# A change to a kernel

A Trainium2 kernel in raw Bass. Each change is traced through the code before it is run; then its result is given, and at the end why.

## The inputs

From the reference program:

~~~python
D_MODEL = 1024
BATCH = 1
SEQ = 256
DEPTH = 1
N_MEM = 256
D_MIX = D_MODEL
HEAD_DIM = 64
NSA_HEADS = 8
NSA_KV_HEADS = 2
NSA_WIDTH = NSA_HEADS * HEAD_DIM
NSA_KV_WIDTH = NSA_KV_HEADS * HEAD_DIM
CONV_WIDTH = D_MIX - NSA_WIDTH
CONV_K = 3
CMP_LEN = 32
CMP_STRIDE = 16
CMP_HIDDEN = 256
SEL_LEN = 64
N_SEL = 16
WINDOW = 512
Q_BLK = 128
ROPE_THETA = 10000.0
XATTN_HEADS = 4
XATTN_HEAD_DIM = D_MODEL // XATTN_HEADS
N_EXPERTS = 32
TOP_K = 4
D_FF = D_MODEL
SWIGLU_LIMIT = 7.0
SWIGLU_ALPHA = 1.702
MOE_BLK = 128
RMS_EPS = 1e-5
NEG_INF = -1e30
FORCED = 1e30
IN_SIZES = (NSA_WIDTH, NSA_KV_WIDTH, NSA_KV_WIDTH, NSA_KV_WIDTH, NSA_KV_WIDTH, NSA_KV_WIDTH, NSA_KV_WIDTH, 3 * NSA_HEADS, CONV_WIDTH, CONV_WIDTH, CONV_WIDTH)
IN_COLS = NSA_WIDTH + 6 * NSA_KV_WIDTH + 3 * NSA_HEADS + 3 * CONV_WIDTH
kernel_name = 'hymba_nsa_shortconv_moe_block'
~~~

The reference program's inputs, by name, type and shape:

~~~text
x: float32 [1, 256, 1024]
mem: float32 [1, 256, 1024]
positions: int32 [1, 256]
g_mix_norm: float32 [1, 1024]
w_mix_in: float32 [1, 1024, 2840]
cmp_pos_k: float32 [1, 32, 64]
cmp_pos_v: float32 [1, 32, 64]
cmp_w1_k: float32 [1, 2048, 256]
cmp_b1_k: float32 [1, 256]
cmp_w2_k: float32 [1, 256, 64]
cmp_w1_v: float32 [1, 2048, 256]
cmp_b1_v: float32 [1, 256]
cmp_w2_v: float32 [1, 256, 64]
conv_w: float32 [1, 3, 512]
g_nsa_out: float32 [1, 512]
g_conv_out: float32 [1, 512]
w_mix_out: float32 [1, 1024, 1024]
g_xattn_norm: float32 [1, 1024]
g_mem_norm: float32 [1, 1024]
w_xq: float32 [1, 1024, 1024]
w_xkv: float32 [1, 1024, 2048]
w_xo: float32 [1, 1024, 1024]
g_moe_norm: float32 [1, 1024]
w_router: float32 [1, 1024, 32]
b_router: float32 [1, 32]
w_gate_up: float32 [1, 32, 1024, 2048]
b_gate_up: float32 [1, 32, 2048]
w_down: float32 [1, 32, 1024, 1024]
b_down: float32 [1, 32, 1024]
g_final: float32 [1024]
~~~

## The kernel

This version passes the check below. Parts that the changes do not touch are left out, as marked.

~~~python
import math
import numpy as np
import concourse.bass as bass
from concourse import mybir
from contextlib import ExitStack
F32 = mybir.dt.float32
F32R = mybir.dt.float32r
BF16 = mybir.dt.bfloat16
I32 = mybir.dt.int32
ALU = mybir.AluOpType
ACT = mybir.ActivationFunctionType
AX = mybir.AxisListType.X
P = 128
BANK = 512
D = 1024
S = 256
T = S // P
KC = D // P
HD = 64
G, J = 2, 4
# ... lines 21 to 24 left out
NCMP, CSTR, CLEN, CHID = 15, 16, 32, 256
MC = CLEN * HD // P
XH, XD = 4, 256
E = 32
FF = 1024
LIM, ALPHA = 7.0, 1.702
SLOTS = 64
ROUNDS = S // SLOTS
RING = 11
# ... lines 34 to 42 left out
R_MIX, R_XA, R_MEM, R_MOE, R_NSA, R_CNV, R_B1, R_CW, R_POS, R_END, R_XG = 0, 8, 16, 24, 32, 36, 40, 44, 56, 88, 88
def links(eng, default):
    count = {}
    def link(ins, sem=None):
        sem = default if sem is None else sem
        key = id(sem)
        count[key] = count.get(key, 0) + 1
        ins.then_inc(sem, 1)
        eng.wait_ge(sem, count[key])
    return link
def trunk(nc, x, mem, positions, g_mix_norm, w_mix_in, cmp_pos_k, cmp_pos_v, cmp_w1_k, cmp_b1_k,
# ... lines 54 to 57 left out
    with ctx:
# ... lines 59 to 71 left out
        XM = sb("XM", [P, 4096])
        MK = sb("MK", [P, 2048 + SMALL])
        convT = sb("convT", [P, CC, S])
        A = sb("A", [P, 8192])
        H = sb("H", [P, T, D])
        XMT = sb("XMT", [P, 4096])
        QK = sb("QK", [P, 4096])
        for part, whole in ((QK_p, QK), (R_p, R), (XM_p, XM), (MK_p, MK), (convT_p, convT), (A_p, A), (H_p, H), (XMT_p, XMT)):
            assert nc.lookup_mloc(part).addr == nc.lookup_mloc(whole).addr
        XS_p, MV_p = XM_p[:, 0:2048], XM_p[:, 2048:4096]
        XS = XM[:, 0:2048].rearrange("p (t n) -> p t n", t=T)
        KT = XM[:, 2048:4096].rearrange("p (k n) -> p k n", k=KC)
        mkf = MK[:, 0:2048]
# ... lines 85 to 88 left out
        ROW_AT = [(R, R_p, kc * ROWC) for kc in range(6)] + [(R, R_p, 22528), (A, A_p, ROWB * ROWC)]
# ... lines 90 to 113 left out
        prm = sb("prm", [P, R_END + KC])
        ones = sb("ones", [P, 1])
        eps = sb("eps", [P, 1])
        ss = sb("ss", [P, 4])
        rst = sb("rst", [P, 4])
# ... lines 119 to 125 left out
        QA, KA = QK[:, 0:2048], QK[:, 2048:4096]
# ... lines 127 to 132 left out
        qT = QA[:, 1024:2048].rearrange("p (j n) -> p j n", j=J)
# ... lines 134 to 179 left out
        UNITS_X, UNITS_V, UNITS, UNITS_O = 3 * KC, 5 * KC, 7 * KC, 9 * KC
# ... lines 181 to 212 left out
        U_FIRST = 2
        U_AT = {0: 6, 1: 3, 2: 5, 3: 4, 4: 4, 5: 4, 6: 4}
        U_AHEAD = 5
        KV_AFTER = {0: 0, 2: 2, 4: 4, 6: 6}
# ... lines 217 to 221 left out
        h_hi = XMT_p[:, 0:2048].rearrange("p (k n) -> p k n", k=KC)
        h_lo = XMT_p[:, 2048:4096].rearrange("p (k n) -> p k n", k=KC)
# ... lines 224 to 230 stand in the diff
        b_raw = convT[:].rearrange("p c n -> p (c n)")[:, 0:BD]
        b_dense = XMT[:, 2048:2048 + 3 * BD // 2].bitcast(BF16).rearrange("p (k n) -> p k n", k=3)
        b_prt = A[0:96, 4096:4096 + BW // 2].bitcast(BF16)
        gcl, ucl, sgm, hmf, orow = (A[:, 5632 + 512 * i:6144 + 512 * i] for i in range(5))
# ... lines 235 to 241 stand in the diff
        xgT = cvf[:, 0:512].rearrange("p (m n) -> p m n", m=KC)
        selT = cvf[:, 512:768]
        selx = cvf[:, 768:896].rearrange("p (t n) -> p t n", t=T)
# ... lines 245 to 249 left out
        bdiff = cvf[0:96, 896:960]
        bsel = cvf[0:96, 960:992].bitcast(BF16)
        lead = cvf[0:96, 992:992 + E]
        rtf = A[:, 7680:8192]
        rank = rtf[:, 0:SLOTS]
        lg = rtf[:, 64:128].rearrange("p (t e) -> p t e", t=T)
        gt = rtf[:, 128:192].rearrange("p (t e) -> p t e", t=T)
        eq = rtf[:, 192:256].rearrange("p (t e) -> p t e", t=T)
        cum = rtf[:, 256:320].rearrange("p (t e) -> p t e", t=T)
        gex = rtf[:, 320:384].rearrange("p (t e) -> p t e", t=T)
        top = rtf[:, 384:400].rearrange("p (t e) -> p t e", t=T)
        need, gsum, gneg = rtf[:, 400:402], rtf[:, 402:404], rtf[:, 404:406]
# ... lines 262 to 267 stand in the diff
        flg = sb("flg", [1, ROUNDS], I32)
        tri = cvf[:, 256:384]
# ... lines 270 to 276 left out
        ps = ctx.enter_context(nc.psum_tensor("ps", [P, 8 * BANK], F32))
        def bank(i, n=1):
            return ps[:, i * BANK:(i + n) * BANK]
        G_BANK, U_BANK, O_BANK, X_BANK, Y_BANK = 0, 1, 2, 3, 4
# ... lines 281 to 291 left out
        ld_bias, act_part = sem("ld_bias"), sem("act_part")
# ... lines 293 to 295 left out
        pool_moe = sem("pool_moe")
# ... lines 297 to 319 left out
        pe_two, dve_two, act_two = sem("pe_two"), sem("dve_two"), sem("act_two")
        act_sp, dve_sp = sem("act_sp"), sem("dve_sp")
        act_rt, dve_rt = sem("act_rt"), sem("dve_rt")
        pe_s2, dve_m2, act_e2, dve_sum2 = sem("pe_s2"), sem("dve_m2"), sem("act_e2"), sem("dve_sum2")
        pe_xo, dve_h2 = sem("pe_xo"), sem("dve_h2")
        pe_lg, dve_ng, act_gx, dve_g, pe_cnt, dve_flg = (sem("pe_lg"), sem("dve_ng"), sem("act_gx"), sem("dve_g"),
                                                        sem("pe_cnt"), sem("dve_flg"))
        arrived = [sem(f"arrived{i}") for i in range(RING)]
        freed = sem("freed")
        m_selx, m_selg, m_bsel, m_gath, m_xg = sem("m_selx"), sem("m_selg"), sem("m_bsel"), sem("m_gath"), sem("m_xg")
# ... lines 330 to 332 left out
        m_y, m_xr, m_xT = sem("m_y"), sem("m_xr"), sem("m_xT")
# ... lines 334 to 345 left out
        CNV_GROUP = [(0, 2), (0, 2), (1, 3), (1, 3), (1, 3), (2, 3), (2, 3), (2, 3)]
        TWO = {x: n + 1 for n, x in enumerate([
# ... lines 348 to 353 stand in the diff
        A_EXP, B_EXP = E - 2, E - 1
        G_EXP = A_EXP - 2 * RING
# ... lines 356 to 363 left out
        def ring_slot(k, j):
            return fill_no(k, j) % RING
# ... lines 366 to 374 left out
        with nc.Block() as block:
            @block.sync
            def _(sp):
# ... lines 378 to 422 left out
                def fill(e, j, slot):
                    if j < GU_FILLS:
                        src = w_gate_up[0, e, j * 2 * P:(j + 1) * 2 * P, :].rearrange("o (p c) n -> p (o c n)", c=2)
                    else:
                        f = (j - GU_FILLS) * 4 * P
                        src = w_down[0, e, f:f + 4 * P, :].rearrange("o (p c) n -> p (o c n)", c=4)
                    return sp.dma_start(ring[slot], src)
                def fill_half(n, h):
                    k, j = STREAM[n]
                    c = slice(h, h + 1) if j < GU_FILLS else slice(2 * h, 2 * h + 2)
                    if j < GU_FILLS:
                        src = w_gate_up[0, k:k + 1, j * 2 * P:(j + 1) * 2 * P, :].rearrange("o (p c) n -> p (o c) n", c=2)
                    else:
                        f = (j - GU_FILLS) * 4 * P
                        src = w_down[0, k:k + 1, f:f + 4 * P, :].rearrange("o (p c) n -> p (o c) n", c=4)
# ... lines 438 to 440 left out
                for n, (k, j) in enumerate(STREAM):
                    if n == FILLS * G_EXP + 2:
                        sp.wait_ge(dve_flg, 1)
                        more = sp.value_load(flg[0:1, 1:2], min_val=0, max_val=1)
                        with sp.If(more > 0):
                            with sp.Fori(0, ROUNDS - 1) as r:
                                on = sp.value_load(flg[0:1, bass.ds(r + 1, 1)], min_val=0, max_val=1)
                                with sp.If(on > 0):
                                    with sp.Fori(0, E) as e:
                                        for i in range(FILLS):
                                            sp.wait_ge(g_freed, r * (E * FILLS) + e * FILLS + i + 1)
# ... lines 452 to 457 stand in the diff
                    if n == 5:
                        sp.wait_ge(pe_s2, T)
# ... lines 460 to 474 stand in the diff
                        for h in range(2):
# ... lines 476 to 481 stand in the diff
                        fill_half(n, 0)
# ... lines 483 to 503 left out
            def _(pool):
# ... lines 505 to 544 left out
                link(nc.gpsimd.iota(iot.rearrange("p (s n) -> p s n", s=2), pattern=[[0, 2], [1, SLOTS]], base=0,
                                    channel_multiplier=0, allow_small_or_imprecise_dtypes=True), pool_moe)
# ... lines 547 to 552 left out
                link(nc.gpsimd.iota(rank, pattern=[[1, SLOTS]], base=1, channel_multiplier=0,
                                    allow_small_or_imprecise_dtypes=True), pool_moe)
                link(nc.gpsimd.iota(koff, pattern=[[-SLOTS, ROUNDS]], base=-1, channel_multiplier=0,
                                    allow_small_or_imprecise_dtypes=True), pool_moe)
# ... lines 557 to 562 stand in the diff
                def root(t, src, junk):
                    link(nc.scalar.activation(junk, src, ACT.Square, accum_out=ss[:, t:t + 1]))
                    return nc.scalar.activation(rst[:, t:t + 1], ss[:, t:t + 1], ACT.Sqrt, bias=eps[:], scale=1.0 / D)
# ... lines 566 to 568 left out
                def x_high(b):
# ... lines 570 to 572 left out
                    for a in range(2):
                        c = 2 * b + a
                        nc.scalar.activation(x_hi[:, c, :], bank(3 + 4 * (b % 2))[:, a * S:(a + 1) * S], ACT.Copy,
                                             scale=gmx[:, c:c + 1]).then_inc(act_xhi, 1)
                def row_high(kc):
# ... lines 578 to 580 left out
                    base, _, at = ROW_AT[kc]
# ... lines 582 to 693 left out
                def kv_out(i):
                    q, t = i // T, i % T
                    act.wait_ge(pe_unit, (q + 4) * KC)
                    dst = MV if q < 2 else k_rows
                    nc.scalar.activation(dst[:, t, (q % 2) * BANK:(q % 2 + 1) * BANK], bank(UNIT_BANKS[3 + q][t]), ACT.Copy,
                                         scale=rst[:, 2 + t:3 + t]).then_inc(act_kv, 1)
# ... lines 700 to 737 left out
                def o_high(t):
                    act.wait_ge(pe_pv, t + 1)
                    o = bank(7 if t == 0 else 3).rearrange("p (j n) -> p j n", j=J)
                    for j in range(J):
                        nc.scalar.activation(mix_hi[0][:, j, t * P:(t + 1) * P], o[:, j, :], ACT.Copy,
                                             scale=prm[:, R_NSA + j:R_NSA + j + 1]).then_inc(act_thi, 1)
# ... lines 744 to 749 left out
                for n in range(T * J):
# ... lines 751 to 754 left out
                        pt_out(n - 1)
# ... lines 756 to 761 stand in the diff
                            hidden_exp()
# ... lines 763 to 765 left out
                    if n == 3:
# ... lines 767 to 773 stand in the diff
                        weight_high(i)
                        i += 1
                act.wait_ge(pe_ss, 1)
                nc.scalar.activation(gsr[:, 0:2], bank(3)[:, 0:2], ACT.Sqrt, bias=eps[:], scale=1.0 / CONVW).then_inc(act_sst, 1)
# ... lines 778 to 785 left out
                nc.scalar.activation(gsr[:, 2:4], bank(2)[:, 0:2], ACT.Sqrt, bias=eps[:], scale=1.0 / NSA).then_inc(act_sst, 1)
                def second(what, t, b, dst, scale=None):
                    act.wait_ge(pe_two, TWO[what, t])
                    nc.scalar.activation(dst, bank(b), ACT.Copy, scale=1.0 if scale is None else scale).then_inc(act_two, 1)
                def split_high(what, t, dst):
# ... lines 791 to 802 stand in the diff
                    unit_high(u)
                for t in range(T):
                    act.wait_ge(dve_h1, T + t + 1)
                    root(t, H[:, t, :], sq_junk[t]).then_inc(act_rt, 1)
# ... lines 807 to 810 left out
                act.wait_ge(dve_rt, 1)
# ... lines 812 to 823 left out
                def pv_second(t):
                    act.wait_ge(pe_two, TWO["pv", t])
                    act.wait_ge(dve_sum2, t + 1)
                    for h in (2, 3):
                        ins = nc.scalar.activation(XS[:, t, h * XD:(h + 1) * XD], bank(4 * t + 3)[:, (h - 2) * XD:(h - 1) * XD],
# ... lines 829 to 845 left out
                nc.scalar.copy(b_dense[:, 2, :], b_raw).then_inc(act_part, 1)
                pv_second(1)
                for u in range(UNITS_O + 6, UNITS_O + 8):
                    unit_high(u)
# ... lines 850 to 870 stand in the diff
                    act.wait_ge(freed, FILLS * (k + 1))
                    nc.scalar.copy(orow, bank(O_BANK)).then_inc(m_o, 1)
# ... lines 873 to 876 left out
                with act.If(more > 0):
                    with act.Fori(0, ROUNDS - 1) as r:
                        on = act.value_load(flg[0:1, bass.ds(r + 1, 1)], min_val=0, max_val=1)
                        with act.If(on > 0):
                            with act.Fori(0, E) as e:
                                act.wait_ge(g_gath, r * (2 * E) + e * 2 + 1)
                                nc.scalar.copy(hmf, bank(X_BANK)).then_inc(g_sg, 1)
                                act.wait_ge(g_gcl, r * E + e + 1)
                                nc.scalar.activation(sgm, gcl, ACT.Sigmoid, scale=ALPHA).then_inc(g_sg, 1)
                                act.wait_ge(g_tr, r * E + e + 1)
                                nc.scalar.copy(hmf, bank(O_BANK)).then_inc(g_hT, 1)
                                act.wait_ge(g_freed, r * (E * FILLS) + e * FILLS + FILLS + SPARE)
                                nc.scalar.copy(orow, bank(O_BANK)).then_inc(g_o, 1)
                for k in range(G_EXP, A_EXP):
# ... lines 891 to 897 stand in the diff
                act.wait_ge(m_gcl, B_EXP + 1)
                nc.scalar.activation(sgm, gcl, ACT.Sigmoid, scale=ALPHA).then_inc(m_sg, 1)
                link(nc.scalar.activation(rst[:, 2:3], eps[:], ACT.Sqrt))
                act.wait_ge(m_tr, B_EXP + 1)
                nc.scalar.copy(sgm, bank(X_BANK)).then_inc(m_hT, 1)
                act.wait_ge(freed, DN_A)
                nc.scalar.copy(orow, bank(O_BANK)).then_inc(m_o, 1)
                act.wait_ge(freed, FILLS * E)
                nc.scalar.copy(orow_b, bank(U_BANK)).then_inc(m_o, 1)
# ... lines 907 to 912 left out
            def _(dve):
# ... lines 914 to 931 left out
                def unit_low(u):
                    dve.wait_ge(act_uhi, u + 1)
                    if UNITS <= u < UNITS_O:
                        V.scalar_tensor_tensor(low(u), raw(u), prm[:, R_XA + u % KC:R_XA + u % KC + 1], high(u),
                                               ALU.mult, ALU.subtract).then_inc(dve_ulo, 1)
                    else:
                        V.tensor_tensor(low(u), raw(u), high(u), ALU.subtract).then_inc(dve_ulo, 1)
# ... lines 939 to 1192 left out
                for u in range(UNITS, UNITS + 2):
                    unit_low(u)
                o_low(1)
                for u in range(UNITS + 2, UNITS + 4):
# ... lines 1197 to 1207 stand in the diff
                def reciprocal_root(t, i):
                    dve.wait_ge(act_rt, T * i + t + 1)
                    link(V.reciprocal(rst[:, t:t + 1], rst[:, t:t + 1]), dve_rt)
                def first_half(x, t):
                    return x[:, t, 0:4, :].rearrange("p c n -> p (c n)")
                def split_low(what, t, high, low):
                    for h in range(2):
                        dve.wait_ge(act_sp, SPLIT[what, t] + h + 1)
# ... lines 1216 to 1248 left out
                def pv_first(t):
# ... lines 1250 to 1253 left out
                    V.tensor_tensor(XS[:, t, 0:BANK].rearrange("p (h n) -> p h n", h=2),
                                    bank(4 * t + 2).rearrange("p (h n) -> p h n", h=2),
                                    csm[:, XH * t:XH * t + 2].unsqueeze(2).to_broadcast([P, 2, XD]), ALU.mult
                                    ).then_inc(dve_two, 1)
                first("pT", 0, 0, P2T[:, 0, 0:2].rearrange("p h m n -> p (h m n)"))
                max2(1)
                for u in range(UNITS_O, UNITS_O + 3):
                    unit_low(u)
                pv_first(0)
                first("pT", 1, 4, P2T[:, 1, 0:2].rearrange("p h m n -> p (h m n)"))
# ... lines 1264 to 1284 stand in the diff
                    link(V.tensor_scalar(eq[:, t, :], lg[:, t, :], fourth, None, ALU.is_equal))
                    V.tensor_tensor_scan(cum[:, t, :], eq[:, t, :], zer, -4.0, ALU.add, ALU.add)
                    link(V.tensor_reduce(need[:, t:t + 1], gt[:, t, :], AX, ALU.add, negate=True))
                    link(V.scalar_tensor_tensor(eq[:, t, :], cum[:, t, :], need[:, t:t + 1], eq[:, t, :], ALU.is_le, ALU.mult))
                    link(V.tensor_tensor(gt[:, t, :], gt[:, t, :], eq[:, t, :], ALU.add), dve_g)
                    link(V.tensor_scalar(gneg[:, t:t + 1], top[:, t, 0:1], -1.0, None, ALU.mult), dve_ng)
                token_rows(0, 0)
# ... lines 1292 to 1307 stand in the diff
                                         koff.unsqueeze(2).to_broadcast([P, ROUNDS, E]), ALU.add))
                def build_selx(dst, c):
# ... lines 1310 to 1312 left out
                def build_selg(dst, c, e):
                    for t in range(T):
                        yield V.tensor_scalar(dst[:, t, :], iot, keys[:, t, c], gtab[:, t, e], ALU.is_equal, ALU.mult)
                def xg_out(dst):
                    return V.tensor_tensor(dst, bank(U_BANK).rearrange("p (m n) -> p m n", m=KC),
# ... lines 1318 to 1338 stand in the diff
                    link(ins, m_selg)
                dve.wait_ge(pe_cnt, T + 1)
# ... lines 1341 to 1344 left out
                def expert(k):
# ... lines 1346 to 1350 left out
                    V.scalar_tensor_tensor(ucl, ucl, 1.0, gcl, ALU.add, ALU.mult).then_inc(m_swi, 1)
                    dve.wait_ge(m_swi, 2 * k + 2)
# ... lines 1353 to 1359 stand in the diff
                    if k + 2 < E:
                        for ins in build_selx(selx, col(k + 2)):
                            ins.then_inc(m_selx, 1)
                    if k + 1 < E:
                        for ins in build_selg(selg, col(k + 1), col(k + 1)):
                            ins.then_inc(m_selg, 1)
                        dve.wait_ge(m_bias, k + 1)
                        V.tensor_scalar(bsel, bdiff, float(k + 1), None, ALU.is_equal).then_inc(m_bsel, 1)
# ... lines 1368 to 1402 left out
                def swiglu(k):
# ... lines 1404 to 1407 left out
                    V.scalar_tensor_tensor(ucl, ucl, 1.0, gcl, ALU.add, ALU.mult).then_inc(m_swi, 1)
                    dve.wait_ge(m_swi, 2 * k + 2)
                    dve.wait_ge(m_sg, k + 1)
# ... lines 1411 to 1417 stand in the diff
                dve.wait_ge(m_sgT, A_EXP + 1)
                V.tensor_copy(selT, bank(G_BANK)[:, 0:S]).then_inc(m_sTc, 1)
                for ins in build_selg(selg, col(B_EXP), col(B_EXP)):
                    ins.then_inc(m_selg, 1)
                dve.wait_ge(freed, GU_B)
                swiglu(B_EXP)
                dve.wait_ge(m_sgT, B_EXP + 1)
# ... lines 1425 to 1434 left out
            def _(pe):
                mm = nc.tensor.matmul
                def tr(dst, src):
                    k = src.shape[0]
                    return nc.tensor.transpose(dst, src, ident[0:k, 0:k])
                def keep_warm(n, b=0):
                    for _ in range(n):
                        mm(bank(b)[:, 0:P], ident[:], ident[:], start=True, stop=True)
# ... lines 1443 to 1736 left out
                def eight_transposes(what, t, src):
                    for c in range(KC):
                        last = tr(bank(4 * t + c // 4)[:, (c % 4) * P:(c % 4 + 1) * P], src[:, c * P:(c + 1) * P])
                    last.then_inc(pe_two, 1)
                def ready(what, t):
                    pe.wait_ge(dve_two, EVICT[what, t])
                    pe.wait_ge(act_two, EVICT[what, t])
# ... lines 1744 to 1753 left out
                def half_rows(t, n, chunks=range(KC)):
                    for c in chunks:
# ... lines 1756 to 1762 stand in the diff
                            last.then_inc(pe_unit, 1)
                    return last
# ... lines 1765 to 1770 left out
                query_rows(0, 1).then_inc(pe_two, 1)
# ... lines 1772 to 1794 left out
                def pv2(t):
# ... lines 1796 to 1800 left out
                    last.then_inc(pe_two, 1)
# ... lines 1802 to 1807 left out
                half_rows(0, 0, range(4))
                ready("pv", 1)
# ... lines 1810 to 1853 stand in the diff
                            last = mm(bank(X_BANK)[s * SLOTS:(s + 1) * SLOTS, :], sel[:, t, :], H[:, t, s * BANK:(s + 1) * BANK],
                                      start=(t == 0), stop=(t == 1), skip_group_check=True)
                    return last
                def gather_transposes():
                    rows = hmf.rearrange("p (a n c) -> p a c n", a=2, c=2)
                    for a in range(2):
# ... lines 1860 to 1869 stand in the diff
                        for b, at in ((G_BANK, 0), (U_BANK, FF)):
# ... lines 1871 to 1893 left out
                def scatter(t, selT=selT, orow=orow):
                    for s in range(2):
# ... lines 1896 to 1907 stand in the diff
                    scatter(0)
                    scatter(1).then_inc(m_y, 1)
                def expert(k):
                    pe.wait_ge(m_bsel, k + 1)
# ... lines 1912 to 1920 stand in the diff
                        pe.wait_ge(m_selx, T * (k + 2))
                        gather(selx).then_inc(m_gath, 1)
                    if k == 0:
                        pe.wait_ge(dve_flg, 1)
                    elif k != G_EXP:
                        if k == 1:
# ... lines 1927 to 1933 stand in the diff
                    h_transposes().then_inc(m_tr, 1)
# ... lines 1935 to 1937 left out
                    bias(O_BANK, 2 * FF, bsel).then_inc(m_bias, 1)
                    for i in range(FILLS - GU_FILLS):
                        j = GU_FILLS + i
                        pe.wait_ge(arrived[ring_slot(k, j)], ring_at(k, j))
# ... lines 1942 to 1950 left out
                with pe.If(more > 0):
# ... lines 1952 to 1979 left out
                    mm(bank(G_BANK)[:, 0:P], ident[:], ident[:], start=True, stop=True).then_inc(g_done, 1)
# ... lines 1981 to 1983 left out
                def gate_up_all(k):
# ... lines 1985 to 1991 stand in the diff
                        gate_up(j, xgT, ring[ring_slot(k, j)]).then_inc(freed, 1)
                def down_ready(k, i):
                    j = GU_FILLS + i
                    pe.wait_ge(arrived[ring_slot(k, j)], ring_at(k, j))
                    return ring[ring_slot(k, j)]
# ... lines 1997 to 2003 stand in the diff
                h_transposes().then_inc(m_tr, 1)
# ... lines 2005 to 2007 left out
                bias(O_BANK, 2 * FF, bsel).then_inc(m_bias, 1)
                gate_up_all(B_EXP)
                down(0, down_ready(A_EXP, 0)).then_inc(freed, 1)
                pe.wait_ge(m_h, B_EXP + 1)
                h_transposes(X_BANK).then_inc(m_tr, 1)
# ... lines 2013 to 2048 left out
~~~

## The check

Each version is built for the chip and then run in the instruction-level simulator with its race detector on. The run must end, and the outputs must be finite and agree with the reference within bounds. A version can fail by a data race, a semaphore race, a deadlock, NaN or inf, wrong values, a read of memory that it has not written, or a refusal by the build. The simulator fills memory that was never written with NaN and refuses most reads of bytes that still belong to an earlier tile.

## Change 1, to the kernel above

~~~diff
--- before.py
+++ after.py
@@ -224,7 +224,7 @@
         sq_junk = [QK[:, 2048 + t * D:2048 + (t + 1) * D] for t in range(T)]
         P2T = xtf.rearrange("p (t h m n) -> p t h m n", t=T, h=XH, m=2)
         R_slot = [R[:, f * 4096:(f + 1) * 4096] for f in range(6)]
-        ring = [R_slot[0], R_slot[2], R_slot[1], R_slot[3], A[:, 0:4096], XM[:, :], R_slot[4], QK[:, :], R_slot[5], XMT[:, :],
+        ring = [R_slot[0], R_slot[2], R_slot[3], R_slot[1], A[:, 0:4096], XM[:, :], R_slot[4], QK[:, :], R_slot[5], XMT[:, :],
                 MK[:, MOE_KEEP:MOE_KEEP + 4096]]
         BW = 2 * FF + D
         BD = BW // 4
@@ -235,7 +235,7 @@
         hTm = hmf.rearrange("p (c n) -> p c n", c=4)
         hT_b, selT_b, orow_b = sgm.rearrange("p (c n) -> p c n", c=4), gcl[:, 0:S], hmf
         junk = [A[:, 6144:7168], A[:, 6144:7168]]
-        h2T = A[:, 5632:7680].rearrange("p (k n) -> p k n", k=KC)
+        h2T = XMT[:, 0:2048].rearrange("p (k n) -> p k n", k=KC)
         h2_junk = convT[:].rearrange("p c n -> p (c n)")[:, 384:896].bitcast(BF16)
         early_junk = convT[:].rearrange("p c n -> p (c n)")
         cvf = convT[:].rearrange("p c n -> p (c n)")
@@ -262,6 +262,8 @@
         koff = rtf[:, 408:408 + ROUNDS]
         zer = rtf[:, 416:448]
         b_late = rtf[:, 448:448 + E]
+        lgp = mkf[:, 320:448]
+        rsum = mkf[:, 448:448 + E]
         w_late = cvf[:, 0:KC * E].rearrange("p (k e) -> p k e", k=KC)
         cmx = mkf[0:1, 704:705]
         token = mkf[0:1, 705:705 + SPARE + 1]
@@ -348,6 +350,7 @@
             ("h1T", 0), ("h1T", 1), ("q", 0), ("qT", 0), ("q", 1), ("qT", 1), ("pT", 0), ("pv", 0),
             ("pT", 1), ("oT", 0), ("pv", 1), ("oT", 1), ("h2T", 0), ("h2T", 1), ("h2T", 2)])}
         EVICT = {x: n + 1 for n, x in enumerate(x for x in TWO if x[0] not in ("h1T", "oT"))}
+        EARLY, LATE = 1, 0
         SPLIT = {("h1T", 0): 0, ("h1T", 1): 2, ("oT", 0): 4, ("oT", 1): 6}
         def chunked(w):
             return w.rearrange("(k p) n -> p k n", p=P)
@@ -452,6 +455,8 @@
                                             fill(bass.ds(e, 1), i, spare_slot(i)).then_inc(g_arr[i % SPARE], 16)
                             sp.wait_ge(g_done, 1)
                     if n == 2:
+                        sp.wait_ge(pe_two, TWO["qT", 0])
+                    if n == 3:
                         sp.wait_ge(pe_two, TWO["q", 1])
                         sp.dma_start(b_raw[:, 0:BANK], b_gate_up[0].rearrange("e (q n) -> (e q) n", q=4)).then_inc(ld_bias, 16)
                         sp.dma_start(b_raw[:, BANK:BD], b_down[0].rearrange("e (q n) -> (e q) n", q=4)).then_inc(ld_bias, 16)
@@ -460,15 +465,16 @@
                         fill_half(5, 1)
                         sp.wait_ge(act_part, 2)
                         for part in range(3):
-                            rows = b_prt[part * E:(part + 1) * E, :]
-                            sp.dma_start(rows[:, 0:2 * FF].rearrange("e (q n) -> e q n", q=4), b_dense[:, part, 0:BANK]).then_inc(ld_bias, 16)
-                            sp.dma_start(rows[:, 2 * FF:BW].rearrange("e (q n) -> e q n", q=4), b_dense[:, part, BANK:BD]).then_inc(ld_bias, 16)
+                            sp.dma_start(b_prt[part * E:(part + 1) * E, :].rearrange("e (q n) -> e q n", q=4), b_dense[:, part, :]
+                                         ).then_inc(ld_bias, 16)
+                        sp.wait_ge(pool_moe, 2)
+                        sp.wait_ge(dve_two, EVICT["pv", 1])
+                        sp.wait_ge(act_two, EVICT["pv", 1])
+                        fill(slice(1, 2), 4, ring_slot(1, 4)).then_inc(arrived[ring_slot(1, 4)], 16)
                         sp.wait_ge(pe_two, TWO["oT", 1])
                         fill_half(5, 0)
-                        sp.wait_ge(ld_bias, 16 * (2 + 6))
+                        sp.wait_ge(ld_bias, 16 * (2 + 3))
                         fill_half(9, 1)
-                        sp.wait_ge(pool_moe, 11)
-                        fill(slice(1, 2), 4, ring_slot(1, 4)).then_inc(arrived[ring_slot(1, 4)], 16)
                         for h in range(2):
                             sp.wait_ge(pe_unit, UNITS + 4 * (h + 1))
                             fill_half(6, h)
@@ -476,6 +482,7 @@
                             sp.wait_ge(pe_xo, 3 + h)
                             fill_half(7, h)
                             fill_half(8, h)
+                        sp.wait_ge(pe_lg, 3)
                         fill_half(9, 0)
                     if n in (RING, RING + GU_FILLS):
                         sp.wait_ge(pe_xo, 5 if n == RING else 6)
@@ -557,6 +564,10 @@
                 link(nc.gpsimd.memset(tri, 0.0))
                 link(nc.gpsimd.affine_select(out=tri, in_=tri, compare_op=ALU.is_ge, fill=1.0, base=0,
                                              pattern=[[-1, P]], channel_multiplier=1), pool_moe)
+                link(nc.gpsimd.memset(rsum, 0.0))
+                for j in range(4):
+                    link(nc.gpsimd.affine_select(out=rsum, in_=rsum, compare_op=ALU.not_equal, fill=1.0, base=-E * j,
+                                                 pattern=[[-1, E]], channel_multiplier=1), pool_moe)
             @block.scalar
             def _(act):
                 link = links(act, act_seq)
@@ -756,6 +767,8 @@
                     if n == 1:
                         hidden_out()
                     if n == 4:
+                        kv_out(KV_AFTER[n])
+                        kv_out(KV_AFTER[n] + 1)
                         o_high(0)
                     for i_u in range(U_AT.get(n, 0)):
                         if n == 1 and i_u == 1:
@@ -767,7 +780,7 @@
                         cmp_out()
                     if n == 6:
                         o_square(0)
-                    if n in KV_AFTER:
+                    if n in KV_AFTER and n != 4:
                         kv_out(KV_AFTER[n])
                         kv_out(KV_AFTER[n] + 1)
                     for _ in MIX_AT.get(n, []):
@@ -791,12 +804,6 @@
                     act.wait_ge(pe_two, TWO[what, t])
                     for h in range(2):
                         nc.scalar.copy(dst[:, 4 * h:4 * h + 4, :], bank(4 * t + h).rearrange("p (c n) -> p c n", c=4)).then_inc(act_sp, 1)
-                def second_gain(what, t, row):
-                    act.wait_ge(pe_two, TWO[what, t])
-                    for c in range(4, KC):
-                        ins = nc.scalar.activation(h2T[:, c, t * P:(t + 1) * P], bank(4 * t + 1)[:, (c - 4) * P:(c - 3) * P],
-                                                   ACT.Copy, scale=prm[:, row + c:row + c + 1])
-                    ins.then_inc(act_two, 1)
                 def last_half(x, t):
                     return x[:, t, 4:8, :].rearrange("p c n -> p (c n)")
                 for u in range(UNITS + 4, UNITS + 8):
@@ -850,21 +857,20 @@
                 split_high("oT", 1, o_hi[1])
                 for u in range(UNITS_O + 8, UNITS_O + 16):
                     unit_high(u)
-                for t in range(T):
-                    act.wait_ge(dve_h2, 3 + t)
-                    root(t, H[:, t, :], h2_junk).then_inc(act_rt, 1)
-                    if t == 0:
-                        second_gain("h2T", t, R_MOE)
-                for t in range(T):
-                    act.wait_ge(dve_ng, t + 1)
+                act.wait_ge(dve_h2, 3)
+                root(EARLY, H[:, EARLY, :], h2_junk).then_inc(act_rt, 1)
+                act.wait_ge(pe_lg, 1)
+                nc.scalar.copy(lgp, bank(6)[:, 0:P]).then_inc(act_rt, 1)
+                act.wait_ge(dve_h2, 4)
+                root(LATE, H[:, LATE, :], junk[0]).then_inc(act_rt, 1)
+                for i, t in enumerate((EARLY, LATE)):
+                    act.wait_ge(dve_ng, i + 1)
                     nc.scalar.activation(gex[:, t, :], lg[:, t, :], ACT.Exp, bias=gneg[:, t:t + 1]).then_inc(act_gx, 1)
-                act.wait_ge(m_gath, 1)
-                nc.scalar.copy(hmf, bank(X_BANK)).then_inc(m_xr, 1)
                 def expert(k):
                     act.wait_ge(m_gcl, k + 1)
                     nc.scalar.activation(sgm, gcl, ACT.Sigmoid, scale=ALPHA).then_inc(m_sg, 1)
                     if k + 1 < E:
-                        act.wait_ge(m_gath, k + 2)
+                        act.wait_ge(m_gath, k + 1)
                         nc.scalar.copy(hmf, bank(X_BANK)).then_inc(m_xr, 1)
                     act.wait_ge(m_tr, k + 1)
                     nc.scalar.copy(hmf, bank(O_BANK)).then_inc(m_hT, 1)
@@ -891,7 +897,7 @@
                     expert(k)
                 act.wait_ge(m_gcl, A_EXP + 1)
                 nc.scalar.activation(sgm, gcl, ACT.Sigmoid, scale=ALPHA).then_inc(m_sg, 1)
-                act.wait_ge(m_gath, B_EXP + 1)
+                act.wait_ge(m_gath, B_EXP)
                 nc.scalar.copy(hmf, bank(X_BANK)).then_inc(m_xr, 1)
                 act.wait_ge(m_tr, A_EXP + 1)
                 nc.scalar.copy(hmf, bank(O_BANK)).then_inc(m_hT, 1)
@@ -1197,11 +1203,9 @@
                     unit_low(u)
                 dve.wait_ge(act_sst, 2)
                 link(V.reciprocal(gsr[:, 2:4], gsr[:, 2:4]))
-                def gain_rows(what, t, row, n):
-                    dve.wait_ge(pe_two, TWO[what, t + n])
-                    V.tensor_tensor(h2T[:, 4 * n:4 * n + 4, t * P:(t + 1) * P], bank(4 * t + n).rearrange("p (c n) -> p c n", c=4),
-                                    prm[:, row + 4 * n:row + 4 * n + 4].unsqueeze(2).to_broadcast([P, 4, P]), ALU.mult
-                                    ).then_inc(dve_two, 1)
+                def gain_rows(t, n):
+                    return V.tensor_tensor(h2T[:, 4 * n:4 * n + 4, t * P:(t + 1) * P], bank(4 * t + n).rearrange("p (c n) -> p c n", c=4),
+                                           prm[:, R_MOE + 4 * n:R_MOE + 4 * n + 4].unsqueeze(2).to_broadcast([P, 4, P]), ALU.mult)
                 def first(what, t, b, dst):
                     dve.wait_ge(pe_two, TWO[what, t])
                     V.tensor_copy(dst, bank(b)).then_inc(dve_two, 1)
@@ -1264,21 +1268,18 @@
                 unit_low(UNITS_O + 3)
                 split_low("oT", 0, o_hi[0], o_lo[0])
                 pv_first(1)
-                for u in range(UNITS_O + 4, UNITS_O + 6):
+                for u in range(UNITS_O + 4, UNITS_O + 8):
                     unit_low(u)
                 split_low("oT", 1, o_hi[1], o_lo[1])
-                for u in range(UNITS_O + 6, UNITS_O + 8):
-                    unit_low(u)
                 def token_rows(t, n):
                     if (t, n) == (1, 0):
                         dve.wait_ge(pe_unit, UNITS + KC)
                     else:
-                        dve.wait_ge(pe_xo, 1 + n + 2 * t)
+                        dve.wait_ge(pe_xo, {(0, 0): 1, (1, 1): 2, (0, 1): 4}[t, n])
                     hn = H[:, t, n * BANK:(n + 1) * BANK]
                     link(V.tensor_tensor(hn, hn, bank(4 * t + 2 + n), ALU.add), dve_h2)
-                def top_four(t):
-                    dve.wait_ge(pe_lg, t + 1)
-                    link(V.scalar_tensor_tensor(lg[:, t, :], bank(4 * t + 2)[:, 0:E], rst[:, t:t + 1], b_late, ALU.mult, ALU.add))
+                def top_four(t, logits):
+                    link(V.scalar_tensor_tensor(lg[:, t, :], logits, rst[:, t:t + 1], b_late, ALU.mult, ALU.add))
                     link(V.max(top[:, t, :], lg[:, t, :]))
                     fourth = top[:, t, 3:4]
                     V.tensor_scalar(gt[:, t, :], lg[:, t, :], fourth, None, ALU.is_gt)
@@ -1292,16 +1293,30 @@
                 for u in range(UNITS_O + 8, UNITS_O + 16):
                     unit_low(u)
                 token_rows(1, 0)
+                token_rows(1, 1)
+                dve.wait_ge(pe_two, TWO["h2T", 0])
+                gain_rows(EARLY, 0)
+                gain_rows(EARLY, 1).then_inc(dve_two, 1)
+                dve.wait_ge(pe_two, TWO["h2T", 1])
+                gain_rows(LATE, 0).then_inc(dve_two, 1)
+                dve.wait_ge(act_rt, T + 1)
+                link(V.reciprocal(rst[:, EARLY:EARLY + 1], rst[:, EARLY:EARLY + 1]), dve_rt)
+                dve.wait_ge(pool_moe, 15)
+                dve.wait_ge(pe_lg, 2)
+                top_four(EARLY, bank(6)[:, P:P + E])
+                def places(t, n):
+                    dve.wait_ge(pe_cnt, n)
+                    link(V.scalar_tensor_tensor(cum[:, t, :], bank(3 + 4 * t)[:, 0:E], 1.0, gt[:, t, :], ALU.add, ALU.mult))
+                    link(V.tensor_scalar(selx[:, t, :], rank, cum[:, t, 0:1], rst[:, t:t + 1], ALU.is_equal, ALU.mult), m_selx)
                 token_rows(0, 1)
-                gain_rows("h2T", 0, R_MOE, 0)
-                reciprocal_root(0, 1)
-                gain_rows("h2T", 1, R_MOE, 0)
-                token_rows(1, 1)
-                gain_rows("h2T", 1, R_MOE, 1)
-                dve.wait_ge(pool_moe, 11)
-                top_four(0)
-                reciprocal_root(1, 1)
-                top_four(1)
+                places(EARLY, 1)
+                dve.wait_ge(pe_two, TWO["h2T", 2])
+                gain_rows(LATE, 1).then_inc(dve_two, 1)
+                dve.wait_ge(act_rt, T + 3)
+                link(V.reciprocal(rst[:, LATE:LATE + 1], rst[:, LATE:LATE + 1]), dve_rt)
+                dve.wait_ge(pe_lg, 3)
+                top_four(LATE, bank(2)[:, 0:E])
+                places(LATE, 2)
                 def make_keys(t):
                     link(V.tensor_tensor(keys[:, t, 0:ROW].rearrange("p (r e) -> p r e", r=ROUNDS),
                                          cum[:, t, :].unsqueeze(1).to_broadcast([P, ROUNDS, E]),
@@ -1318,21 +1333,20 @@
                                            prm[:, R_XG:R_XG + KC].unsqueeze(2).to_broadcast([P, KC, SLOTS]), ALU.mult)
                 def col(e):
                     return slice(e, e + 1)
-                for t in range(T):
-                    dve.wait_ge(pe_cnt, t + 1)
-                    link(V.scalar_tensor_tensor(cum[:, t, :], bank(3 + 4 * t)[:, 0:E], 1.0, gt[:, t, :], ALU.add, ALU.mult))
-                    link(V.tensor_scalar(selx[:, t, :], rank, cum[:, t, 0:1], rst[:, t:t + 1], ALU.is_equal, ALU.mult), m_selx)
-                make_keys(0)
-                make_keys(1)
+                link(V.tensor_scalar(bsel, bdiff, 0.0, None, ALU.is_equal), m_bsel)
+                make_keys(EARLY)
+                for a in range(2):
+                    dve.wait_ge(m_xT, a + 1)
+                    c = slice(4 * a, 4 * a + 4)
+                    link(V.tensor_tensor(xgT[:, c, :], bank(6)[:, 4 * a * SLOTS:4 * (a + 1) * SLOTS].rearrange("p (m n) -> p m n", m=4),
+                                         prm[:, R_XG + 4 * a:R_XG + 4 * a + 4].unsqueeze(2).to_broadcast([P, 4, SLOTS]), ALU.mult), m_xg)
+                make_keys(LATE)
                 dve.wait_ge(act_gx, 2)
                 link(V.tensor_tensor(gex, gex, gt, ALU.mult))
                 link(V.tensor_reduce(gsum, gex, AX, ALU.add))
                 link(V.reciprocal(gsum, gsum))
                 for t in range(T):
                     link(V.tensor_scalar(gtab[:, t, :], gex[:, t, :], gsum[:, t:t + 1], None, ALU.mult))
-                link(V.tensor_scalar(bsel, bdiff, 0.0, None, ALU.is_equal), m_bsel)
-                dve.wait_ge(m_xT, 1)
-                link(xg_out(xgT), m_xg)
                 for ins in build_selx(selx, col(1)):
                     link(ins, m_selx)
                 for ins in build_selg(selg, col(0), col(0)):
@@ -1353,7 +1367,7 @@
                     dve.wait_ge(m_sg, k + 1)
                     V.tensor_tensor(ucl, ucl, sgm, ALU.mult).then_inc(m_h, 1)
                     if k + 1 < E:
-                        dve.wait_ge(m_xT, k + 2)
+                        dve.wait_ge(m_xT, k + 3)
                         xg_out(xgT).then_inc(m_xg, 1)
                     dve.wait_ge(m_sgT, k + 1)
                     V.tensor_copy(selT, bank(G_BANK)[:, 0:S]).then_inc(m_sTc, 1)
@@ -1411,7 +1425,7 @@
                     V.tensor_tensor(ucl, ucl, sgm, ALU.mult).then_inc(m_h, 1)
                 dve.wait_ge(freed, GU_A)
                 swiglu(A_EXP)
-                dve.wait_ge(m_xT, B_EXP + 1)
+                dve.wait_ge(m_xT, B_EXP + 2)
                 xg_out(xgT).then_inc(m_xg, 1)
                 dve.wait_ge(m_bias, A_EXP + 1)
                 V.tensor_scalar(bsel, bdiff, float(B_EXP), None, ALU.is_equal).then_inc(m_bsel, 1)
@@ -1756,7 +1770,7 @@
                         u = UNITS_O + n * KC + c
                         if c % 4 == 0:
                             pe.wait_ge(dve_sp, SPLIT["oT", t] + c // 4 + 1)
-                        if t == 0:
+                        if t == n:
                             pe.wait_ge(dve_ulo, u + 1)
                         last = split_mm(bank(4 * t + 2 + n), o_hi[t][:, c, :], o_lo[t][:, c, :], high(u), low(u), c)
                         if (t, n) == (1, 0):
@@ -1810,44 +1824,62 @@
                 eight_transposes("oT", 1, XS[:, 1, :])
                 half_rows(0, 0, range(4, KC)).then_inc(pe_xo, 1)
                 half_rows(1, 0)
-                half_rows(0, 1).then_inc(pe_xo, 1)
+                half_rows(1, 1).then_inc(pe_xo, 1)
                 def router(t, chunks):
                     for kc in chunks:
                         last = mm(bank(4 * t + 2)[:, 0:E], h2T[:, kc, t * P:(t + 1) * P], w_late[:, kc, :],
                                   start=(kc == 0), stop=(kc == KC - 1))
                     return last
+                def router_parts(t):
+                    for kc in range(KC):
+                        j = kc % 4
+                        last = mm(bank(6)[j * E:(j + 1) * E, 0:P], w_late[:, kc, :], h2T[:, kc, t * P:(t + 1) * P],
+                                  start=(kc < 4), stop=(kc >= 4), skip_group_check=True)
+                    return last
                 def four_transposes(n, src):
                     for c in range(4 * n, 4 * n + 4):
-                        last = tr(bank(4 + n)[:, (c % 4) * P:(c % 4 + 1) * P], src[:, c * P:(c + 1) * P])
+                        last = tr(bank(n)[:, (c % 4) * P:(c % 4 + 1) * P], src[:, c * P:(c + 1) * P])
                     last.then_inc(pe_two, 1)
-                half_rows(1, 1, range(4)).then_inc(pe_xo, 1)
-                pe.wait_ge(dve_h2, 3)
-                eight_transposes("h2T", 0, H[:, 0, :])
-                four_transposes(0, H[:, 1, :])
-                half_rows(1, 1, range(4, KC)).then_inc(pe_xo, 1)
-                ready("h2T", 0)
-                pe.wait_ge(pool_moe, 11)
-                router(0, range(4))
                 def y_start(t, cols=range(2)):
                     for n in cols:
                         mm(bank(Y_BANK + 2 * t + n), ident[:], H[:, t, n * BANK:(n + 1) * BANK], start=True, stop=False,
                            skip_group_check=True)
+                half_rows(0, 1, range(2))
+                pe.wait_ge(dve_h2, 3)
+                eight_transposes("h2T", EARLY, H[:, EARLY, :])
+                half_rows(0, 1, range(2, 4)).then_inc(pe_xo, 1)
+                four_transposes(0, H[:, LATE, :])
+                pe.wait_ge(dve_two, EVICT["h2T", 0])
+                pe.wait_ge(pool_moe, 15)
+                router_parts(EARLY).then_inc(pe_lg, 1)
+                half_rows(0, 1, range(4, 6))
+                pe.wait_ge(act_rt, T + 2)
+                mm(bank(6)[:, P:P + E], lgp, rsum, start=True, stop=True, skip_group_check=True).then_inc(pe_lg, 1)
+                half_rows(0, 1, range(6, KC)).then_inc(pe_xo, 1)
+                pe.wait_ge(dve_two, EVICT["h2T", 1])
+                router(LATE, range(4))
+                pe.wait_ge(dve_g, 1)
+                mm(bank(7)[:, 0:E], tri, gt[:, EARLY, :], start=True, stop=True).then_inc(pe_cnt, 1)
                 pe.wait_ge(dve_h2, 4)
-                four_transposes(1, H[:, 1, :])
-                router(0, range(4, KC)).then_inc(pe_lg, 1)
-                pe.wait_ge(dve_two, EVICT["h2T", 1])
-                router(1, range(4))
+                four_transposes(1, H[:, LATE, :])
+                y_start(LATE, range(1))
                 pe.wait_ge(dve_two, EVICT["h2T", 2])
-                router(1, range(4, KC)).then_inc(pe_lg, 1)
-                y_start(0)
-                pe.wait_ge(dve_g, 1)
-                mm(bank(3)[:, 0:E], tri, gt[:, 0, :], start=True, stop=True).then_inc(pe_cnt, 1)
-                mm(bank(7)[:, 0:E], ones[:, 0:1].to_broadcast([P, P]), gt[:, 0, :], start=True, stop=False)
+                router(LATE, range(4, KC)).then_inc(pe_lg, 1)
+                def first_gather(t, chunks):
+                    for m in chunks:
+                        at = (m % 2) * BANK + (m // 4) * 2 * P + (m // 2) % 2
+                        last = mm(bank(6)[:, m * SLOTS:(m + 1) * SLOTS], H[:, t, at:at + 2 * P - 1:2], selx[:, t, :],
+                                  start=(t == EARLY), stop=(t == LATE), skip_group_check=True)
+                    return last
+                pe.wait_ge(m_selx, 1)
+                first_gather(EARLY, range(KC))
+                mm(bank(3)[:, 0:E], ones[:, 0:1].to_broadcast([P, P]), gt[:, EARLY, :], start=True, stop=False)
                 pe.wait_ge(dve_g, 2)
-                mm(bank(7)[:, 0:E], tri, gt[:, 1, :], start=False, stop=True).then_inc(pe_cnt, 1)
+                mm(bank(3)[:, 0:E], tri, gt[:, LATE, :], start=False, stop=True).then_inc(pe_cnt, 1)
                 for t in range(T):
                     last = mm(bank(2)[0:1, E:2 * E], ones[:, 0:1], gt[:, t, :], start=(t == 0), stop=(t == 1))
                 last.then_inc(pe_cnt, 1)
+                y_start(LATE, range(1, 2))
                 def gather(sel):
                     for t in range(T):
                         for s in range(2):
@@ -1860,10 +1892,14 @@
                         for c in range(2):
                             last = tr(bank(U_BANK)[:, (2 * a + c) * P:(2 * a + c + 1) * P], rows[:, a, c, :])
                     return last
+                quarters = b_prt.rearrange("p (q n) -> p q n", q=4)
                 def bias(b, at, which):
                     for s in range(2):
-                        last = mm(bank(b)[s * SLOTS:(s + 1) * SLOTS, :], which, b_prt[:, at + s * BANK:at + (s + 1) * BANK],
-                                  start=True, stop=False, skip_group_check=True)
+                        if at == 2 * FF:
+                            row = quarters[:, 2 * s:2 * s + 2, BANK:BD]
+                        else:
+                            row = quarters[:, 2 * (at // FF) + s, 0:BANK]
+                        last = mm(bank(b)[s * SLOTS:(s + 1) * SLOTS, :], which, row, start=True, stop=False, skip_group_check=True)
                     return last
                 def gate_up(j, xg, w, half=None):
                     for c in range(2):
@@ -1896,12 +1932,10 @@
                         last = mm(bank(Y_BANK + 2 * t + s), selT[s * SLOTS:(s + 1) * SLOTS, t * P:(t + 1) * P],
                                   orow[s * SLOTS:(s + 1) * SLOTS, :], start=False, stop=False, skip_group_check=True)
                     return last
-                keep_warm(2)
                 pe.wait_ge(m_selx, T)
-                gather(selx).then_inc(m_gath, 1)
-                pe.wait_ge(m_xr, 1)
-                gather_transposes().then_inc(m_xT, 1)
-                pe.wait_ge(ld_bias, 16 * (2 + 6))
+                first_gather(LATE, range(4)).then_inc(m_xT, 1)
+                first_gather(LATE, range(4, KC)).then_inc(m_xT, 1)
+                pe.wait_ge(ld_bias, 16 * (2 + 3))
                 def scatter_rows(k):
                     pe.wait_ge(m_o, k)
                     pe.wait_ge(m_sTc, k)
@@ -1912,9 +1946,12 @@
                     if k >= 1:
                         pe.wait_ge(m_sTc, k)
                     bias(G_BANK, 0, bsel)
-                    pe.wait_ge(m_xg, k + 1)
+                    if k >= 1:
+                        pe.wait_ge(m_xg, k + 2)
                     bias(U_BANK, FF, bsel)
                     for j in range(GU_FILLS):
+                        if k == 0 and j < 2:
+                            pe.wait_ge(m_xg, j + 1)
                         pe.wait_ge(arrived[ring_slot(k, j)], ring_at(k, j))
                         gate_up(j, xgT, ring[ring_slot(k, j)], pe_xo if (k, j) == (0, 0) else None).then_inc(freed, 1)
                     if k + 1 < E:
@@ -1927,7 +1964,7 @@
                             y_start(1)
                         scatter_rows(k)
                     if k + 1 < E:
-                        pe.wait_ge(m_xr, k + 2)
+                        pe.wait_ge(m_xr, k + 1)
                         pe.wait_ge(m_swi, 2 * k + 1)
                         gather_transposes().then_inc(m_xT, 1)
                     pe.wait_ge(m_h, k + 1)
@@ -1985,7 +2022,7 @@
                     pe.wait_ge(m_bsel, k + 1)
                     pe.wait_ge(m_sTc, k)
                     bias(G_BANK, 0, bsel)
-                    pe.wait_ge(m_xg, k + 1)
+                    pe.wait_ge(m_xg, k + 2)
                     bias(U_BANK, FF, bsel)
                     for j in range(GU_FILLS):
                         pe.wait_ge(arrived[ring_slot(k, j)], ring_at(k, j))
@@ -1997,7 +2034,7 @@
                 gate_up_all(A_EXP)
                 pe.wait_ge(m_selx, T * (B_EXP + 1))
                 gather(selx).then_inc(m_gath, 1)
-                pe.wait_ge(m_xr, B_EXP + 1)
+                pe.wait_ge(m_xr, B_EXP)
                 pe.wait_ge(m_swi, 2 * A_EXP + 1)
                 gather_transposes().then_inc(m_xT, 1)
                 pe.wait_ge(m_h, A_EXP + 1)
~~~

### Trace

1. The diff, in order.
- `ring`: entries 2 and 3 swap `R_slot[1]` and `R_slot[3]`.
- `h2T` moves to `XMT[:, 0:2048]`.
- New `lgp = mkf[:, 320:448]`, `rsum = mkf[:, 448:480]`; `EARLY, LATE = 1, 0`.
- SP: new wait at n == 2, bias loads move to n == 3; six bias DMAs become three (`ld_bias` 16·5); fill (1,4) moves earlier under `pool_moe` 2 and the "pv" evictions; `pe_lg` 3 before `fill_half(9, 0)`.
- Pool: `rsum` memset and four selects, `pool_moe` 11 to 15.
- ACT: `kv_out` order at n == 4; `second_gain` removed; roots reordered, `lgp` copy from bank 6; first gather copy removed, `m_gath` waits lowered by one.
- DVE: `gain_rows`, `token_rows`, `top_four`, `places` reordered; `xgT` built from bank 6 in two halves; `m_xT` waits raised by one.
- PE: `half_rows` order; `router_parts` and the `rsum` matmul in bank 6; `four_transposes` to banks 0, 1; banks 3 and 7 swap; `first_gather` into bank 6; `bias` reads `quarters`; `m_xg`, `m_xr` waits shifted.

2. `pe_xo` and `dve_h2`. PE increments: (0,0) gives 1, (1,1) gives 2, the first half of (0,1) gives 3, its end gives 4. DVE's table `{(0, 0): 1, (1, 1): 2, (0, 1): 4}` agrees. `dve_h2`: (0,0) 1, (1,0) 2, (1,1) 3, (0,1) 4. At 3 all of `H[:, 1]` is final, as `root(EARLY…)` and `eight_transposes` need; `four_transposes(0, H[:, LATE])` reads columns 0:512, final at 1. `if t == n` puts the `dve_ulo` waits on (0,0) and (1,1), now the first users of each unit. SP's `pe_xo` 3 and 4 still follow the last reads of each half of the n = 1 units.

3. Deadlock? `act_rt` stands at T = 2, then root EARLY 3, `lgp` copy 4, root LATE 5. DVE waits 3 and 5, PE waits T + 2 = 4. Chain: `router_parts` (`pe_lg` 1), ACT copy, `rsum` matmul (`pe_lg` 2), `top_four(EARLY)` (`dve_g` 1), `token_rows(0, 1)` (`dve_h2` 4, needs `pe_xo` 4, issued before PE's `dve_g` wait), `pe_cnt` 1, `places(EARLY, 1)`, transposes, `gain_rows(LATE, 1)`, `pe_lg` 3. ACT's `dve_ng` 1 wait comes after root LATE, which DVE needs only later. SP's `pe_lg` 3 needs no ring fill. No cycle forms.

4. Expert counters. `m_xT`: 1 and 2 from `first_gather`, then expert k gives k + 3, as DVE waits; B_EXP + 2 = A_EXP + 3 agrees. `m_xg`: 1, 2, then k + 3 after expert k, so expert k waits k + 2. `m_gath` and `m_xr` start in expert 0 and give k + 1; A_EXP gives B_EXP. `bias(U_BANK…)` at k = 0 without an `m_xg` wait: bank 1's last reader `gain_rows(LATE, 1)` is covered by `EVICT["h2T", 2]`. `ld_bias`: 2 + 3 DMAs = 80.

5. Bias layout. BW = 3072, BD = 768, `quarters` is [96, 4, 768]. Gate half s is quarter s, up half s is quarter 2 + s, columns 0:512; down half s is quarters 2s, 2s + 1, 256 columns each. This matches the `(e q) n` load.

6. `router_parts`. kc 0..3 write partitions 32j:32j + 32 of bank 6 with `start=True`, kc 4..7 accumulate. Each group has its own quadrant, so the groups are independent. `rsum[p, i]` is 1 where p − 32j − i = 0, so `lgp.T @ rsum` sums the four parts into [token, expert]. The matmul at columns 128:160 waits for the ACT copy. Bank 6 was read earlier by `gain_rows`? Those read banks 4, 5; `token_rows(1, 0)` read bank 6 before `dve_h2` 3. Ordered.

7. `first_gather` accumulation. For t = EARLY, m = 0..7 write `bank(6)[:, 64m:64m + 64]`, all 128 partitions, each with `start=(t == EARLY)` true. For t = LATE the same eight regions are written with `start` false and must add. Do eight groups open in one bank survive? The Trainium skill, "PSUM — Partial Sum Buffer", states that a first-flagged matmul clears the written bits over the whole 2 KiB bank on the quadrants it writes, and that two groups open in one bank and quadrant cannot both use the flag: the later add overwrites, with no error.
- m = 0: clears bank 6, sets columns 0:64.
- m = 1: clears again, sets 64:128; columns 0:64 are now clear.
- m = 7: clears, sets 448:512 only.
- LATE m = 0..6 find clear bits and overwrite the EARLY sums; m = 7 adds.
The matmuls between the passes go to banks 3, 2 and 5 and restore nothing. `skip_group_check=True` is passed, and the simulator follows the bits. So chunks 0..6 of `xgT` for expert 0 lose the tokens of tile 1: those slots hold zeros, since `selx[:, LATE]` is zero there. The `gather` function differs in that its s groups use partitions 0:64 and 64:128, separate quadrants. Every tile-1 token routed to expert 0 (128·4/32 = 16 if even) gets an expert output from one eighth of its features. The values are finite and wrong on every schedule.

8. Bank conflicts nearby. `first_gather(EARLY)` waits `m_selx` 1, which follows `top_four(EARLY)`'s read of bank 6. DVE's a = 0 read of `bank(6)[:, 0:256]` waits only `m_xT` 1, while PE goes on with `first_gather(LATE, range(4, KC))` into columns 256:512, same bank and quadrants. The same skill page states that this collides on the chip even on disjoint columns. The bytes are disjoint, so whether the race detector reports it is open; the Trainium skill does not say. `y_start(LATE, range(1))` writes bank 4 after `EVICT["h2T", 0]`. The one-partition matmul into `bank(2)[0:1, 32:64]` follows `dve_g` 2, after DVE's bank 2 read. For k = 1, `y_start(1)` writes bank 6 after `m_xg` 3.

9. Moved SBUF. `h2T` overwrites `XMT[:, 0:2048]`; `fill_half(9, 0)` into it waits `pe_lg` 3, the last router matmul. Whether `o_hi`/`o_lo` live there and are still read by `half_rows(0, 1)` is in lines left out. Also left out: the last users of `R_slot[3]` and `R_slot[1]` for the ring swap, `MOE_KEEP`, and earlier users of `mkf[:, 320:480]`. `junk[0]` is `A[:, 6144:7168]`, free of `h2T` now; ACT's later writes to `sgm` and `hmf` follow `dve_ng` 2, which descends from `act_rt` 5. The memset of `rsum` is linked before the selects.

10. Weighing. The counters agree and no deadlock appears. The bank 6 overlap of step 8 is possible and may be reported as a race during the run, as may an unseen reuse in step 9. The lost accumulation of step 7 is certain on every schedule and follows from printed lines. The forecast is a run that ends with finite outputs that differ from the reference for tile-1 tokens of expert 0, with a bank-conflict report as the second candidate.

Verdict before the run: it gives wrong values (chance of passing: 7 in 100).

### Result

The version failed with a data race.

~~~text
PsumBankConflict: PSUM bank conflict (core 0): DVE READ(ps) and the earlier PE WRITE(ps) both use PSUM bank 6, partitions 0-31, and nothing orders them: the earlier instruction is PE instruction #1175 and engine DVE is only synchronized with PE instructions through #1171.
Prior Instruction I-4623 :  PE Matmult out=[dt.float32@ps_set+3520:[[4096, 128], [1, 64]]] in=[dt.float32@convT_set+768:[[1024, 128], [1, 64]], dt.float32@H_set+769:[[2048, 128], [2, 128]]] start_tensor_calc=False stop_tensor_calc=True tile_size=(128, 128) tile_position=(0, 0)  update:S[m_xT]++1
Current Instruction I-2426 : DVE TensorTensor wait:S[m_xT]>=1 out=[dt.float32@convT_set:[[1024, 128], [1, 256]]] in=[dt.float32@ps_set+3072:[[4096, 128], [1, 256]], dt.float32@prm_set+88:[[96, 128], [1, 4], [0, 64]]] op=AluOpType.mult  update:S[m_xg]++1
~~~

## Trying a fix

Step 8 found this conflict: the a = 0 read I-2426, after `m_xT` 1, meets I-4623 in bank 6. The second half needs its own bank; bank 7 is free after `places(EARLY, 1)`, keeping the overlap. Step 7's repeated starts also need mending: one start per bank.

~~~diff
--- before.py
+++ after.py
@@ -1339,5 +1339,5 @@
                     dve.wait_ge(m_xT, a + 1)
                     c = slice(4 * a, 4 * a + 4)
-                    link(V.tensor_tensor(xgT[:, c, :], bank(6)[:, 4 * a * SLOTS:4 * (a + 1) * SLOTS].rearrange("p (m n) -> p m n", m=4),
+                    link(V.tensor_tensor(xgT[:, c, :], bank(6 + a)[:, 0:4 * SLOTS].rearrange("p (m n) -> p m n", m=4),
                                          prm[:, R_XG + 4 * a:R_XG + 4 * a + 4].unsqueeze(2).to_broadcast([P, 4, SLOTS]), ALU.mult), m_xg)
                 make_keys(LATE)
@@ -1869,6 +1869,6 @@
                     for m in chunks:
                         at = (m % 2) * BANK + (m // 4) * 2 * P + (m // 2) % 2
-                        last = mm(bank(6)[:, m * SLOTS:(m + 1) * SLOTS], H[:, t, at:at + 2 * P - 1:2], selx[:, t, :],
-                                  start=(t == EARLY), stop=(t == LATE), skip_group_check=True)
+                        last = mm(bank(6 + m // 4)[:, (m % 4) * SLOTS:(m % 4 + 1) * SLOTS], H[:, t, at:at + 2 * P - 1:2], selx[:, t, :],
+                                  start=(t == EARLY and m % 4 == 0), stop=(t == LATE), skip_group_check=True)
                     return last
                 pe.wait_ge(m_selx, 1)
~~~

DVE's first read now stays in bank 6 while PE writes bank 7. The count in bank 7 is read before `m_selx` 1, and `y_start(1)` comes after `m_xg` 3. One start per bank leaves the other three regions clear, so EARLY overwrites and LATE adds. No count changes. Left-out buffer lifetimes, the swapped ring entries and later expert code could still hide a fault, but the printed order makes passing likely. Chance of passing: 83 in 100.

The patched version passed the check.

The run confirms both hunks together: the second half is now written to bank 7, so DVE may still read bank 6 meanwhile without a conflict, and the outputs agree with the reference. The patch cures the conflict and gives up no wait and no overlap, at the price of bank 7 for the second half. The start flags were not tested alone, so the run does not show what they did by themselves. The patched version was not run on a chip.

## Why change 1 failed

The rule comes from the Trainium skill, "PSUM — Partial Sum Buffer": guard PSUM by bank × quadrant, not by address. The page states that such an overlap on the chip raises a collision error and mostly gives the reader wrong data, so a chip is exposed too (not run). Before the change, one increment of `m_xT` followed all of `gather_transposes`, and `xg_out` read the bank once after it.

The trace in hindsight. Step 8 named the right pair but left it open: "The bytes are disjoint, so whether the race detector reports it is open". It had itself cited the bank rule, which does not depend on the bytes.

Step 10 then called the overlap "possible". Only the collision in time is possible. The missing order is certain: `dve.wait_ge(m_xT, a + 1)` at a = 0 can be met before `first_gather(LATE, range(4, KC))` completes, and no later wait joins that read to those writes. A conflict is reported during the run, while wrong values show only at the final comparison, so it should have ranked first.

Step 7's lost accumulation holds on a recount: LATE m = 0..6 overwrite and m = 7 adds. Its effect on the outputs was not run, since the conflict ended the run first. The patched version does not have it. The counts of steps 2 to 4 stand.

To carry over. When a run of matmuls is split into two increments so that another engine can start reading PSUM early, check that the later matmuls write a different bank or quadrant, or that a wait orders them against the read, because different columns are not enough. An unordered pair of accesses by two engines in one bank × quadrant ranks ahead of a wrong-value fault, which shows only at the end of the run.
